# A change to a kernel

A Trainium2 kernel in raw Bass. Each change is traced through the code before it is run; then its result is given, and at the end why.

## The inputs

From the reference program:

~~~python
D_MODEL = 1024
BATCH = 1
SEQ = 512
DEPTH = 2
DEC_BATCH = 8
DEC_SEQ = 1
PAST_LEN = 4096
PAGE_SIZE = 128
N_META = 16
N_MIXERS = 2
N_RET_LAYERS = (DEPTH + 1) // 2
N_CONV_LAYERS = DEPTH // 2
RET_HEADS = 4
RET_DK = D_MODEL // RET_HEADS
RET_DV = 2 * RET_DK
RET_VDIM = RET_HEADS * RET_DV
RET_IN = 2 * D_MODEL + 2 * RET_VDIM
RET_CHUNK = 128
ROPE_BASE = 10000.0
CONV_DIM = D_MODEL
CONV_WIDTH = 3
D_FF = 2816
FFN_CONV_WIDTH = 3
NORM_EPS = 1e-6
GN_EPS = 1e-6
kernel_name = "retnet_shortconv_convffn_decoder_step"
_drawn_inputs = setup_inputs
def setup_inputs(seed: int = 0) -> dict:
    key = jax.random.key(seed)
    ks = jax.random.split(key, 20)
    nrm = jax.random.normal
    f32 = jnp.float32
    return {
        "x_prompt": nrm(ks[0], (BATCH, SEQ, D_MODEL), f32),
        "x_sample": nrm(ks[1], (DEC_BATCH, DEC_SEQ, D_MODEL), f32),
        "state_ret": 0.05 * nrm(ks[2], (N_RET_LAYERS, DEC_BATCH, RET_HEADS, RET_DK, RET_DV), f32),
        "state_conv": nrm(ks[3], (N_CONV_LAYERS, DEC_BATCH, CONV_WIDTH - 1, CONV_DIM), f32),
        "state_ffn": nrm(ks[4], (DEPTH, DEC_BATCH, FFN_CONV_WIDTH - 1, D_FF), f32),
        "meta_tokens": nrm(ks[5], (N_META, D_MODEL), f32),
        "norm_mix": 1.0 + 0.05 * nrm(ks[6], (DEPTH, D_MODEL), f32),
        "norm_ffn": 1.0 + 0.05 * nrm(ks[7], (DEPTH, D_MODEL), f32),
        "norm_final": 1.0 + 0.05 * nrm(ks[8], (D_MODEL,), f32),
        "w_ret_in": nrm(ks[9], (N_RET_LAYERS, D_MODEL, RET_IN), f32) * D_MODEL ** -0.5,
        "w_ret_out": nrm(ks[10], (N_RET_LAYERS, RET_VDIM, D_MODEL), f32) * RET_VDIM ** -0.5,
        "w_sc_in": nrm(ks[11], (N_CONV_LAYERS, D_MODEL, 3 * CONV_DIM), f32) * D_MODEL ** -0.5,
        "w_sc_conv": nrm(ks[12], (N_CONV_LAYERS, CONV_WIDTH, CONV_DIM), f32) * CONV_WIDTH ** -0.5,
        "w_sc_out": nrm(ks[13], (N_CONV_LAYERS, CONV_DIM, D_MODEL), f32) * CONV_DIM ** -0.5,
        "w_ffn_in": nrm(ks[14], (DEPTH, D_MODEL, 2 * D_FF), f32) * D_MODEL ** -0.5,
        "w_ffn_conv": nrm(ks[15], (DEPTH, FFN_CONV_WIDTH, D_FF), f32) * FFN_CONV_WIDTH ** -0.5,
        "b_ffn_conv": 0.02 * nrm(ks[16], (DEPTH, D_FF), f32),
        "w_ffn_out": nrm(ks[17], (DEPTH, D_FF, D_MODEL), f32) * D_FF ** -0.5,
    }
def setup_inputs(seed=0):
    import zlib
    import numpy as np
    out = dict(_drawn_inputs(seed))
    spreads = {}
    factors = {'b_ffn_conv': 3.849}
    for name, (base, spread) in spreads.items():
        noise = np.random.default_rng([zlib.crc32(name.encode()), seed]).standard_normal(out[name].shape)
        drawn = base * np.exp(spread * noise) if base else spread * noise
        out[name] = __import__('jax').numpy.asarray(drawn.astype(out[name].dtype))
    for name, factor in factors.items():
        out[name] = (out[name] * factor).astype(out[name].dtype)
    return out
~~~

## The kernel

This version passes the check below. Parts that the changes do not touch are left out, as marked.

~~~python
from contextlib import ExitStack
import numpy as np
import concourse.bass as bass
from concourse import mybir
F32 = mybir.dt.float32
F32R = mybir.dt.float32r
ACT = mybir.ActivationFunctionType
ALU = mybir.AluOpType
P = 128
D = 1024
KD = D // P
N_META, SEQ, NB = 16, 512, 8
TP = N_META + SEQ
T = TP + NB
HEADS, DK, DV = 4, 256, 512
VDIM = HEADS * DV
DFF = 2816
JF = DFF // P
PAST = 4096
EPS = 1e-6
BLK = [(128 * j, min(128, TP - 128 * j)) for j in range(5)]
CUT = 256
PCOL = [0, 256, 384, 656, 800]
PTOT = 824
N_LATE = TP - CUT
DEC_Q, DEC_ROW = N_LATE, 2 * N_LATE
DEC_STATE, DEC_TAIL, DEC_ALL = DEC_ROW + 5, DEC_ROW + 6, DEC_ROW + 30
TILE = 32
C_RET = 10
C_FFN = (10, 14)
N_RET = T - C_RET
N_SC = T - 12
UNIT = 1024
NR, NS = 2, 4
U_HEAD = 16
U_FFN_IN = [HEADS * U_HEAD, HEADS * U_HEAD + 44 + 22 + 24 + 8]
U_FFN_OUT = [u + 44 for u in U_FFN_IN]
U_SC_IN = U_FFN_OUT[0] + 22
U_SC_OUT = U_SC_IN + 24
U_ALL = U_FFN_OUT[1] + 22
X_SETUP = 0
PAIR_A, PAIR_B = (1, 2), (0, 3)
PAIRS = (PAIR_A, PAIR_B)
INNER = (1, 2, 3, 1)
DOWN = PAIR_A + PAIR_B
XW_RET = X_SETUP + 8 * HEADS
XW_FFN = [XW_RET + 8, XW_RET + 24]
XW_SC = XW_RET + 16
N_CONST = 9
QL_ZERO = N_CONST + 2
Z_AT = (2, 4, 7, 8)
SEED = 3
FIN_A = (0, 256)
FIN_B = (256, 520)
FIN_SQ = (0, 1, 3, 4)
FIN_STAT = (6, 1, 7)
FIN_ROWS_DVE = (1, 3, 4, 5)
FIN_ROWS_ACT = (1, 1, 2, 3)
FF_CONV, FF_BIAS, FF_ROWS = 32, 38, 40
D_MIX, D_FFN, D_FINAL, D_CONV, D_STATE, D_ROWS = 0, 2, 4, 5, 8, 24
def build(nc, io):
    ctx = ExitStack()
    def sem(name):
        return ctx.enter_context(nc.semaphore(name))
    def sb(name, shape, dt=F32, scope=ctx):
        return scope.enter_context(nc.sbuf_tensor(name, shape, dt))
    with ctx:
        X = sb("x_res", [P, KD, T])
        with ExitStack() as s0:
            YT = sb("y_t", [P, KD, 520], scope=s0)
        HH = sb("h_hi", [P, KD * T + P], F32R)
        HL = sb("h_lo", [P, KD * T + P], F32R)
        RAW = sb("w_raw", [P, NR, UNIT])
        WH = sb("w_hi", [P, NS, UNIT], F32R)
        WL = sb("w_lo", [P, NS, UNIT], F32R)
        TMP = sb("tmp", [P, 5, T])
        R = sb("rms", [P, T])
        RN = sb("rms_rows", [P, 5])
        CF = sb("ffn_consts", [P, JF, FF_ROWS])
        CD = sb("model_consts", [P, KD, D_ROWS])
        GF = [sb(f"ffn_last{l}", [P, 10, JF]) for l in range(2)]
        GC = sb("conv_last", [P, 10, KD])
        IDENT = sb("ident", [P, P])
        MEAN_D = sb("mean_d", [P, P])
        MEAN_V = sb("mean_v", [P, P])
        EPST = sb("eps", [P, 1])
        HT = sb("h_tail", [P, KD, TILE])
        SEEDT = sb("seed", [P, 8])
        MIX = sb("mix_gain", [P, KD])
        SEL = sb("row_sum", [P, NB])
        KM = TMP[:].rearrange("p a n -> p (a n)")[:, 0:2 * DV]
        KV = TMP[:].rearrange("p a n -> p (a n)")[:, 2 * T:2 * T + 2 * DV]
        VT = TMP[:, 4, 0:P]
        PS = ctx.enter_context(nc.psum_tensor("ps", [P, 8, 512], F32))
        VSCR = nc.dram_tensor("v_scratch", (NB, DV), F32, kind="Internal").ap()
        with ExitStack() as s1:
            SQ = sb("x_squares", [P, KD, T], scope=s1)
        with ExitStack() as s2:
            with ExitStack() as s3:
                VB = sb("v_bcast", [P, NB, DV], scope=s3)
            ZRH = sb("ret_z_hi", [P, 4, N_RET], F32R, scope=s2)
            ZRL = sb("ret_z_lo", [P, 4, N_RET], F32R, scope=s2)
            S = sb("states", [P, NB, 2 * DV], scope=s2)
            O = sb("q_k_or_out", [P, 4, T], scope=s2)
            Q, K = O[:, 0:2, :], O[:, 2:4, :]
            V = sb("v_rows", [P, 5, DV], scope=s2)
            KN = sb("k_rows", [P, 5, DK], scope=s2)
            G = sb("gate", [P, 4 * N_RET], scope=s2)
            PR = sb("scores", [P, PTOT], scope=s2)
            OS = sb("dec_out_rows", [P, DV], scope=s2)
            QG = sb("dec_q", [P, 2, NB], scope=s2)
            QM = sb("dec_q_spread", [P, 2, 96], scope=s2)
            KD8 = sb("dec_k", [P, 2, NB], scope=s2)
            DEC = sb("decay", [P, DEC_ALL], scope=s2)
            QL = sb("late_q_decayed", [P, 2, N_LATE + NB], scope=s2)
            COS = sb("cos_r", [P, T], scope=s2)
            SIN = sb("sin_r", [P, T], scope=s2)
        with ExitStack() as s4:
            ZH = sb("z_hi", [P, JF, N_SC], F32R, scope=s4)
            ZL = sb("z_lo", [P, JF, N_SC], F32R, scope=s4)
        with ExitStack() as s5:
            YN = sb("y_rows", [P, 4, D], scope=s5)
            YS = sb("y_samples", [P, KD, NB], scope=s5)
# ... lines 124 to 131 left out
        vb_in = [sem(f"vb_in{half}") for half in range(2)]
        head_stored, rows_seen = sem("head_stored"), sem("rows_seen")
        const_ready = sem("const_ready")
        unit_done = sem("unit_done")
        mix_in = sem("mix_in")
        part_in = [sem(f"first_part_in{n}") for n in range(2)]
        part_hi, part_lo = sem("first_part_hi"), sem("first_part_lo")
        qk_scaled = sem("qk_scaled")
        h_tail, tail_read, v_tail = sem("h_tail"), sem("v_tail_raw_read"), sem("v_tail")
        v_acc = sem("v_block_done")
        stat_done, rows_stat = sem("stat_done"), sem("rows_stat")
        score_done, knat_done, kv_done = sem("score_done"), sem("knat_done"), sem("kv_done")
        mid_done, mid_ready, ql_ready = sem("mid_kv_done"), sem("mid_kv_ready"), sem("late_q_ready")
        inner_done, samp_done, ot_done = sem("inner_done"), sem("samp_done"), sem("ot_done")
        gstat_done, gate2_done = sem("gstat_done"), sem("gate2_done")
        down_done = sem("down_done")
        hi_ready = sem("hi_ready")
        h_hi, h_sq, rstd, rows_rstd = sem("h_hi_ready"), sem("h_sq"), sem("rstd"), sem("rows_rstd")
        v_ready, kn_ready, kv_ready = sem("v_ready"), sem("kn_ready"), sem("kv_ready")
        samp_kv, o_ready, os_ready = sem("samp_kv"), sem("o_ready"), sem("os_ready")
        o_sq, g_std, g_silu, z_hi = sem("o_sq"), sem("g_std"), sem("g_silu"), sem("ret_z_hi_ready")
        conv_some, ff_silu, ff_hi = sem("conv_some"), sem("ff_silu"), sem("ff_hi")
        warm, y_ready = sem("warm"), sem("y_ready")
        lo_ready = sem("lo_ready")
        x_written, prep_step, cr_ready = sem("x_written"), sem("prep_step"), sem("cos_r_ready")
# ... lines 157 to 169 left out
        def spans(w):
            w0 = w + (-w) % 4
            at = 0 if w0 == w else 512 - w0
            return ((0, at, w0), (1, 0, 2 * w - w0))
        def halves(ap, a=2):
            if a == 2 and spans(ap.shape[-1] // 2)[0][1]:
                return ap
            return ap.rearrange("p (a n) -> p a n", a=a)
        def slot(s, w):
            at = spans(w)[0][1]
            if at:
                return PS[:].rearrange("p b n -> p (b n)")[:, 1024 * s + at:1024 * s + at + 2 * w]
            return PS[:, 2 * s:2 * s + 2, 0:w]
        def h_cols(t, k, c, n):
            return t[:, k * T + c:k * T + c + n]
# ... lines 185 to 187 left out
        def _(pool):
            pool.memset(IDENT[:], 0.0).then_inc(const_ready, 1)
            pool.memset(MEAN_D[:], 1.0 / D).then_inc(const_ready, 1)
            pool.memset(MEAN_V[:], 1.0 / DV).then_inc(const_ready, 1)
            pool.memset(EPST[:], EPS).then_inc(const_ready, 1)
            pool.memset(HH[:, KD * T:].bitcast(F32), 0.0).then_inc(const_ready, 1)
            pool.memset(HL[:, KD * T:].bitcast(F32), 0.0).then_inc(const_ready, 1)
            pool.memset(HT[:], 0.0).then_inc(const_ready, 1)
            pool.memset(TMP[:, 3, 0:NB], 0.0).then_inc(const_ready, 1)
            pool.wait_ge(const_ready, 1)
            pool.affine_select(out=IDENT[:], in_=IDENT[:], compare_op=ALU.not_equal, fill=1.0, base=0,
                               pattern=[[-1, P]], channel_multiplier=1).then_inc(const_ready, 1)
            pool.memset(SEEDT[:, 0:1], 0.0).then_inc(unit_done, NS)
            pool.memset(SEEDT[:, 1:2], 0.0).then_inc(hi_ready, NR)
            pool.memset(SEEDT[:, 2:3], 0.0).then_inc(lo_ready, NR)
            pool.memset(SEEDT[:, 3:4], 0.0).then_inc(up_read, SEED)
            pool.memset(SEEDT[:, 4:5], 0.0).then_inc(sc_read, SEED)
            pool.memset(QM[:], 0.0).then_inc(const_ready, 1)
            pool.memset(QL[:, :, N_LATE:], 0.0).then_inc(const_ready, 1)
            pool.wait_ge(ys_out, 1)
            pool.dma_start(io["y_sample"], YS[:].rearrange("p k b -> p (k b)")).then_inc(ys_sent, 16)
        @block.sync
        def _(sp):
            def load(c, m=0, i=0):
                need = m * i + (c + 1)
                sp.wait_ge(hi_ready, need)
                sp.wait_ge(lo_ready, need)
                if c == U_SC_IN + 4:
                    sp.sem_inc(head_stored, 1)
                src = w_all[bass.ds(m * i + c, 1)].rearrange("o p n -> (o p) n")
                sp.dma_start(RAW[:, c % NR, :], src).then_inc(raw_in[c % NR], 16)
            def in_heads(h, n):
                if 6 <= n <= 9:
                    sp.wait_ge(tail_read, 4 * h + (n - 5))
                load(n, U_HEAD, h)
            def x_tile(k):
                sp.dma_start(X[:, k, :], io["x_all"][:, k, :]).then_inc(x_in[k], 16)
# ... lines 225 to 241 left out
            def head(h, first):
# ... lines 243 to 246 left out
                else:
                    sp.wait_ge(s_upd, NB * h)
                sp.dma_start(DEC[:], io["decay"][h]).then_inc(dec_in, 16)
                for b in range(NB):
                    if not first:
# ... lines 252 to 255 left out
                for n in range(7, 11):
                    in_heads(h, n)
                sp.wait_ge(v_tail, 4 * h + 4)
                sp.dma_start(VSCR, V[16:24, 4, :]).then_inc(v_sent, 16)
                sp.wait_ge(v_sent, 16 * h + 16)
# ... lines 261 to 277 left out
            def ffn_units(l):
                with sp.Fori(0, JF // 2) as i:
                    for n in range(4):
                        load(U_FFN_IN[l] + n, 4, i)
                for n in range(22):
                    load(U_FFN_OUT[l] + n)
                    if n == 4:
                        sp.wait_ge(gf_kept, JF * (l + 1))
                        sp.dma_start(io["ffn_last"][l], GF[l][:].rearrange("p t j -> p (t j)")).then_inc(sent, 16)
# ... lines 287 to 303 left out
        def _(pe):
            mm = pe.matmul
            def three(s, w, lhs, xh, xl, first, last):
                wh, wl = lhs
                for n, (a, b) in enumerate(((wh, xh), (wh, xl), (wl, xh))):
                    lo = 0
                    for half, at, n_col in spans(w):
                        out = mm(PS[:, 2 * s + half, at:at + n_col], a, b[:, lo:lo + n_col],
                                 start=first and n == 0, stop=last and n == 2)
                        lo += n_col
                return out
            def unit_ready(c, m=0, i=0):
                pe.wait_ge(lo_ready, m * i + (NR + c + 1))
            def lhs_pair(c, kk, e):
                lo = kk * 256 + e * P
                return WH[:, c % NS, lo:lo + P], WL[:, c % NS, lo:lo + P]
            def pair_of_k(c0, slots, c, w, m=0, i=0, h_ready=None, between=None):
                for half in range(2):
# ... lines 322 to 331 left out
                    out.then_inc(unit_done, 1)
            def statistic(s, ones, src, w):
                lo = 0
                for half, at, n_col in spans(w):
                    out = mm(PS[:, 2 * s + half, at:at + n_col], ones[:], src[:, lo:lo + n_col], start=True, stop=True)
                    lo += n_col
                return out
            def norm_statistic(norm, x_all, n):
                pe.wait_ge(ss_sum, 7 * (norm + 1))
                pe.wait_ge(x_written, x_all)
                statistic(3, MEAN_D, TMP[:, 2, 0:n], n // 2).then_inc(stat_done, 1)
            def first_qk():
                pe.wait_ge(const_ready, 2)
                for _ in range(10):
                    mm(PS[:, 7, 0:P], MEAN_D[:], MEAN_D[:], start=True, stop=True)
                pe.wait_ge(const_ready, N_CONST)
                for k in range(KD):
                    if k < 2:
# ... lines 350 to 369 left out
            def head(h, first, last):
# ... lines 371 to 377 left out
                def v_tail_part(n):
                    for kk in range(2):
                        k = 2 * (n - 4) + kk
                        for c in range(4):
                            out = mm(PS[TILE * c:TILE * c + TILE, 0, 0:P], HT[:, k, :], RAW[:, n % NR, kk * DV + c * P:kk * DV + c * P + P],
                                     start=k == 0, stop=k == KD - 1)
                    out.then_inc(tail_read, 1)
# ... lines 385 to 410 left out
                for j, (m0, mn) in enumerate(BLK):
# ... lines 412 to 414 left out
                    if j in (3, 4):
                        out.then_inc(knat_done, 1)
                where = [(2, 0), (4, 0), (5, 0), (0, 0), (0, 144)]
                for j, (m0, mn) in enumerate(BLK):
                    if j == 0:
                        pe.wait_ge(v_ready, 3 * h + 2)
                        pe.wait_ge(v_some, 2 * h + 1)
                    elif j == 1:
                        pe.wait_ge(v_ready, 3 * h + 3)
                    elif j == 2:
                        pe.wait_ge(v_some, 2 * h + 2)
                    for e in range(2):
                        bank, at = where[j]
                        rows, m1 = (24, T) if j == 4 else (mn, CUT if j < 2 else TP)
                        out = mm(PS[0:rows, bank, at:at + m1 - m0], K[:, e, m0:m0 + rows], Q[:, e, m0:m1], start=e == 0, stop=e == 1)
                    if j in (0, 2, 4):
                        out.then_inc(score_done, 1)
                pe.wait_ge(kn_ready, 5 * h + 5)
                pe.wait_ge(v_tail, 4 * h + 4)
                for js in ((0, 1), (2, 3, 4)):
                    for e in range(2):
                        if js[0] == 2:
                            pe.wait_ge(mid_ready, 2 * h + e + 1)
                        for j in js:
                            mn = BLK[j][1]
                            out = mm(PS[:, 6 + e, :], KN[0:mn, j, e * P:(e + 1) * P], V[0:mn, j, :], start=j in (0, 2), stop=j in (1, 4))
                        if js[0] == 0:
                            out.then_inc(mid_done, 1)
                out.then_inc(kv_done, 1)
                pe.wait_ge(qm_ready, 3 * h + 3)
                for b0 in (0, 4):
                    for c in range(4):
                        pe.wait_ge(s_in[b0 + c], 16 * h + 16)
                    for e in range(2):
                        for c in range(4):
                            at = (b0 + c) * NB
                            out = mm(PS[TILE * c:TILE * c + TILE, 1, :], QM[:, e, at:at + TILE], S[:, b0 + c, e * DV:(e + 1) * DV],
                                     start=b0 == 0 and e == 0, stop=b0 == 4 and e == 1)
                out.then_inc(samp_done, 1)
                pe.wait_ge(p_ready, 5 * h + 5)
                pe.wait_ge(ql_ready, 2 * h + 2)
                pe.wait_ge(const_ready, QL_ZERO)
                for dt in range(4):
                    if dt == 2:
# ... lines 459 to 477 left out
                for dt in range(4):
                    row = mm(PS[:, 0, dt * NB:(dt + 1) * NB], OS[:, dt * P:(dt + 1) * P], SEL[:],
                             start=True, stop=True)
                row.then_inc(ot_done, 1)
                def gate_part(u, slots, kk, e):
                    k = 4 * (u % 2) + kk
                    return three(slots[e], N_RET // 2, lhs_pair(u, kk, e), h_cols(HH, k, C_RET, N_RET),
                                 h_cols(HL, k, C_RET, N_RET), k == 0, k == KD - 1)
# ... lines 486 to 539 left out
                def body(i, first):
                    if first:
                        pe.wait_ge(x_written, x_all - 2)
                        pair_of_k(c0, PAIR_A, u0, w, h_ready=8 * norm, between=lambda: norm_statistic(norm, x_all, n_in))
                        pe.wait_ge(rstd, norm + 1)
                    else:
                        pe.wait_ge(up_read, 2 * i + (JF * l + SEED))
                        pair_of_k(c0, PAIR_A, u0, w, 4, i)
                        pe.wait_ge(gate_read, 2 * i + JF * l)
                    pair_of_k(c0 + 2, PAIR_B, u0 + 2, wo, 4, i)
# ... lines 550 to 553 left out
                def down(t, c, j, kk, only=None):
                    at = kk * 512 + t * P
                    wh, wl = WH[:, c % NS, at:at + P], WL[:, c % NS, at:at + P]
                    for q, (a, z) in enumerate(((wh, ZH), (wh, ZL), (wl, ZH))):
                        lo = 0
                        for half, to, n_col in parts:
                            if only in (None, half):
                                out = mm(PS[:, 2 * DOWN[t] + half, to:to + n_col], a, z[:, j, lo:lo + n_col],
                                         start=j == 0 and q == 0, stop=j == JF - 1 and q == 2)
                            lo += n_col
                    return out
# ... lines 565 to 588 left out
            def final(down):
                def finish(half):
                    for t in range(4):
                        for v in (9, 10):
                            if half == 0 and t == 0:
                                unit_ready(U_FFN_OUT[1] + 11 + v)
                            for kk in range(2):
                                out = down(t, U_FFN_OUT[1] + 11 + v, 2 * v + kk, kk, half)
                        out.then_inc(fin_acc, 1)
                        yield t
                def row_squares(tile, half, first=False, last=False):
                    for b in (2 * half, 2 * half + 1):
                        out = mm(PS[:, FIN_STAT[half], 300 + b:301 + b], TMP[:, tile, b * P:b * P + P], MEAN_D[:, 0:1],
                                 start=first and b == 2 * half, stop=last and b == 2 * half + 1)
                    return out
                def sample_squares(tile, first=False, last=False):
                    return mm(PS[:, FIN_STAT[2], 308:316], MEAN_D[:], TMP[:, tile, SEQ:SEQ + NB], start=first, stop=last)
                def y_rows(bank, b, ks):
                    for k in ks:
                        out = pe.transpose(PS[:, bank, (k % 4) * P:(k % 4 + 1) * P], YT[:, k, b * P:b * P + P], IDENT[:])
                    out.then_inc(fin_t, 1)
# ... lines 610 to 630 left out
                pe.wait_ge(fin_sq, 8)
                row_squares(FIN_SQ[3], 1, last=True).then_inc(fin_stat, 1)
                pe.wait_ge(fin_root, 1)
                y_rows(6, 1, range(4, 8))
# ... lines 635 to 638 left out
                sample_squares(FIN_SQ[2])
                sample_squares(FIN_SQ[3], last=True).then_inc(fin_stat, 1)
                pe.wait_ge(fin_y, 8)
                y_rows(3, 2, range(4, 8))
# ... lines 643 to 683 left out
        def _(act):
# ... lines 685 to 688 left out
            def split_hi(c, m=0, i=0):
                act.wait_ge(unit_done, m * i + (c + 1))
                rounds = c // NR + 1
                act.wait_ge(raw_in[c % NR], (16 * m // NR) * i + 16 * rounds)
                fn(WH[:, c % NS, :], RAW[:, c % NR, :], ACT.Copy).then_inc(hi_ready, 1)
            def norm_tile(k, norm, c, n, g):
                if g is not None:
                    fn(h_cols(HH, k, c, n), X[:, k, c:c + n], ACT.Copy, scale=CD[:, k, g:g + 1]).then_inc(h_hi, 1)
                else:
                    fn(YT[:, k, :], X[:, k, c:c + n], ACT.Copy, scale=CD[:, k, D_FINAL:D_FINAL + 1]).then_inc(y_ready, 1)
                if k >= 2:
                    act.wait_ge(ss_sum, 7 * norm + k - 1)
                fn(TMP[:, k % 2, 0:n], X[:, k, c:c + n], ACT.Square).then_inc(h_sq, 1)
            def root(s, w, dst, done):
                fn(dst, slot(s, w), ACT.Sqrt, bias=EPST[:]).then_inc(done, 1)
            act.wait_ge(const_ready, N_CONST)
            fn(SEEDT[:, 7:8], EPST[:], ACT.Square).then_inc(warm, 1)
            def first_part(n):
                act.wait_ge(part_in[n], 16)
                fn(WH[:, 0, 256 * n:256 * n + 256], RAW[:, 0, 256 * n:256 * n + 256], ACT.Copy).then_inc(part_hi, 1)
            def round_x(k):
                act.wait_ge(x_in[k], 16)
                fn(h_cols(HH, k, 0, T), X[:, k, :], ACT.Copy, scale=MIX[:, k:k + 1]).then_inc(h_hi, 1)
            def square_x(k):
                fn(SQ[:, k, :], X[:, k, :], ACT.Square).then_inc(h_sq, 1)
# ... lines 714 to 719 left out
            act.wait_ge(raw_in[0], 16)
            fn(WH[:, 0, 512:], RAW[:, 0, 512:], ACT.Copy).then_inc(hi_ready, 1)
            round_x(2)
            round_x(3)
# ... lines 724 to 744 left out
            def head(h, first, last):
                for n in range(2 if first else 0, 5):
                    split_hi(n + NS, U_HEAD, h)
                act.wait_ge(rn_ready, 2)
                act.wait_ge(tail_read, 4 * h + 4)
                if first:
                    act.wait_ge(prep_step, 12)
                fn(VT, PS[:, 0, 0:P], ACT.Copy, scale=RN[:, 4:5]).then_inc(v_ready, 1)
                for b in (0, 2):
                    act.wait_ge(v_acc, 3 * h + b + 1)
                    fn(V[:, b, :], PS[:, 2 + b, :], ACT.Copy, scale=RN[:, b:b + 1]).then_inc(v_ready, 1)
                act.wait_ge(dec_in, 16 * h + 16)
                act.wait_ge(knat_done, 2 * h + 1)
                for j, (m0, mn) in enumerate(BLK):
                    if j == 4:
                        act.wait_ge(knat_done, 2 * h + 2)
                    src = PS[0:mn, (6, 6, 7, 7, 1)[j], (j % 2) * DK:(j % 2 + 1) * DK]
                    fn(KN[0:mn, j, :], src, ACT.Copy, scale=DEC[0:mn, DEC_ROW + j:DEC_ROW + j + 1]).then_inc(kn_ready, 1)
                for n in range(5, 7):
                    split_hi(n + NS, U_HEAD, h)
                for e in range(2):
                    act.wait_ge(mid_done, 2 * h + e + 1)
                    fn(KM[:, e * DV:(e + 1) * DV], PS[:, 6 + e, :], ACT.Copy).then_inc(mid_ready, 1)
                split_hi(7 + NS, U_HEAD, h)
                def outer(b):
                    if b in (0, NB // 2):
                        act.wait_ge(vb_in[b // (NB // 2)], 16 * h + 16)
                    if b >= 2:
                        act.wait_ge(s_upd, 8 * h + (b - 1))
                    for e in range(2):
                        at = (b % 2) * 1024 + e * DV
                        fn(G[:, at:at + DV], VB[:, b, :], ACT.Copy, scale=KD8[:, e, b:b + 1]).then_inc(samp_kv, 1)
                act.wait_ge(samp_done, h + 1)
                fn(OS[:], PS[:, 1, :], ACT.Copy).then_inc(os_ready, 1)
                outer(0)
                outer(1)
                for dt in range(4):
                    outer(dt + 2)
                    act.wait_ge(inner_done, 4 * h + (dt + 1))
                    at = 1024 * INNER[dt] + CUT
                    fn(O[:, dt, :], PS[:].rearrange("p b n -> p (b n)")[:, at:at + T], ACT.Copy).then_inc(o_ready, 1)
                outer(6)
                outer(7)
# ... lines 788 to 795 left out
                def silu(t):
                    act.wait_ge(g_lin, 4 * h + (t + 1))
                    g = G[:, t * N_RET:(t + 1) * N_RET]
                    fn(g, g, ACT.Silu).then_inc(g_silu, 1)
                def z_round(dt):
                    act.wait_ge(z_mul, 8 * h + Z_AT[dt])
                    fn(ZRH[:, dt, :], O[:, dt, C_RET:], ACT.Copy).then_inc(z_hi, 1)
                silu(0)
                silu(1)
# ... lines 805 to 823 left out
            for b in range(NB):
                act.wait_ge(s_out[b], 16 * HEADS)
            def ffn(l, norm_no):
                c0, n_in = C_FFN[l], T - C_FFN[l]
                n_out, u0 = n_in - 2, U_FFN_IN[l]
                def body(i, first):
# ... lines 830 to 834 left out
                    for t in range(2):
                        act.wait_ge(up_read, 2 * i + (JF * l + SEED + t + 1))
                        j = 2 * i + t
                        fn(TMP[:, 2 + t, 0:n_out - NB], TMP[:, t, 0:n_out - NB], ACT.Identity,
                           bias=CF[:, bass.ds(j, 1), FF_BIAS + l], scale=CF[:, bass.ds(j, 1), FF_CONV + 3 * l]).then_inc(conv_some, 1)
                        fn(TMP[:, 2 + t, n_out - NB:n_out], CF[:, bass.ds(j, 1), 16 * l:16 * l + NB].rearrange("p o b -> p (o b)"),
                           ACT.Copy).then_inc(conv_some, 1)
                    split_hi(u0 + 2 + NS, 4, i)
                    for t in range(2):
# ... lines 844 to 846 left out
                    for t in range(2):
                        act.wait_ge(ff_mul, 2 * i + (JF * l + t + 1))
                        fn(ZH[:, bass.ds(2 * i + t, 1), 0:n_out].rearrange("p o n -> p (o n)"), TMP[:, 2 + t, 0:n_out],
                           ACT.Copy).then_inc(ff_hi, 1)
                body(0, True)
                with act.Fori(1, JF // 2) as i:
                    body(i, False)
            def down_norm(l, norm_no, c, n, g):
                for m in range(22):
                    if m % 11 == 10 and (g is not None or m == 10):
                        for k in range(4 * (m // 11), 4 * (m // 11) + 4):
                            act.wait_ge(x_written, XW_FFN[l] - 8 + k + 1)
                            norm_tile(k, norm_no, c, n, g)
                    c_u = U_FFN_OUT[l] + m + NS
                    if c_u < U_ALL:
                        split_hi(c_u)
            ffn(0, 1)
            down_norm(0, 2, 12, N_SC, D_MIX + 1)
            def sc_body(i, first):
                for pair in range(2):
# ... lines 867 to 871 left out
                    for t in range(2):
                        j = 4 * i + 2 * pair + t
                        act.wait_ge(sc_read, 12 * i + (SEED + 6 * pair + 3 + t))
                        fn(TMP[:, 2 + t, 2:N_SC - NB], TMP[:, t, 0:N_SC - NB - 2], ACT.Copy,
                           scale=CD[:, bass.ds(j, 1), D_CONV]).then_inc(conv_some, 1)
                        fn(TMP[:, 2 + t, N_SC - NB:N_SC], CD[:, bass.ds(j, 1), D_STATE:D_STATE + NB].rearrange("p o b -> p (o b)"),
                           ACT.Copy).then_inc(conv_some, 1)
                    for n in range(4, 6):
                        split_hi(U_SC_IN + NS + 6 * pair + n, 12, i)
                    for t in range(2):
                        act.wait_ge(sc_read, 12 * i + (SEED + 6 * pair + 5 + t))
                        fn(ZH[:, bass.ds(4 * i + 2 * pair + t, 1), 2:].rearrange("p o n -> p (o n)"), TMP[:, 2 + t, 2:N_SC],
                           ACT.Copy).then_inc(ff_hi, 1)
            sc_body(0, True)
            with act.Fori(1, 2) as i:
# ... lines 887 to 896 left out
            def fin_square(half, t):
                c0, c1 = (FIN_A, FIN_B)[half]
                act.wait_ge(fin_x, 4 * half + t + 1)
                if half == 0 and t < 2:
                    act.wait_ge(ss_sum, 31)
                fn(TMP[:, FIN_SQ[t], c0:c1], X[:, 4 + t, 16 + c0:16 + c1], ACT.Square).then_inc(fin_sq, 1)
            def fin_scale(half, t):
                c0, c1 = (FIN_A, FIN_B)[half]
                fn(YT[:, 4 + t, c0:c1], X[:, 4 + t, 16 + c0:16 + c1], ACT.Copy, scale=CD[:, 4 + t, D_FINAL:D_FINAL + 1]).then_inc(fin_y, 1)
            def fin_rows(b, half, bank):
                fn(YN[:, b, 512 * half:512 * half + 512], PS[:, bank, :], ACT.Copy, scale=RN[:, b:b + 1]).then_inc(rows_act, 1)
# ... lines 908 to 931 left out
        def _(dve):
            tt, ts, stt = dve.tensor_tensor, dve.tensor_scalar, dve.scalar_tensor_tensor
            def split_lo(c, m=0, i=0):
                dve.wait_ge(hi_ready, m * i + (NR + c + 1))
                tt(WL[:, c % NS, :], RAW[:, c % NR, :], WH[:, c % NS, :].bitcast(F32), ALU.subtract).then_inc(lo_ready, 1)
            def norm_tile(k, norm, c, n, g):
                if g is not None:
                    dve.wait_ge(h_hi, 8 * norm + k + 1)
                    stt(h_cols(HL, k, c, n), X[:, k, c:c + n], CD[:, k, g:g + 1], h_cols(HH, k, c, n).bitcast(F32),
                        ALU.mult, ALU.subtract).then_inc(h_lo, 1)
                dve.wait_ge(h_sq, 8 * norm + k + 1)
                if k == 1:
                    tt(TMP[:, 2, 0:n], TMP[:, 0, 0:n], TMP[:, 1, 0:n], ALU.add).then_inc(ss_sum, 1)
                elif k > 1:
                    dve.wait_ge(ss_sum, 7 * norm + k - 1)
                    tt(TMP[:, 2, 0:n], TMP[:, 2, 0:n], TMP[:, k % 2, 0:n], ALU.add).then_inc(ss_sum, 1)
            dve.wait_ge(const_ready, N_CONST)
            for r in (0, 4):
                dve.tensor_copy(SEL[:, r:r + 4], IDENT[:, r:r + 3 * TILE + 4:TILE + 1]).then_inc(sel_ready, 1)
            def first_part(n):
                dve.wait_ge(part_hi, n + 1)
                at = slice(256 * n, 256 * n + 256)
                tt(WL[:, 0, at], RAW[:, 0, at], WH[:, 0, at].bitcast(F32), ALU.subtract).then_inc(part_lo, 1)
            def rest_x(k):
                dve.wait_ge(x_in[k], 16)
                dve.wait_ge(h_hi, k + 1)
                stt(h_cols(HL, k, 0, T), X[:, k, :], MIX[:, k:k + 1], h_cols(HH, k, 0, T).bitcast(F32),
                    ALU.mult, ALU.subtract).then_inc(h_lo, 1)
            def sum_x(k):
                dve.wait_ge(h_sq, k + 1)
                if k > 1:
                    dve.wait_ge(ss_sum, k - 1)
                tt(TMP[:, 2, :], SQ[:, 0, :] if k == 1 else TMP[:, 2, :], SQ[:, k, :], ALU.add).then_inc(ss_sum, 1)
# ... lines 965 to 969 left out
            dve.wait_ge(hi_ready, NR + 1)
            tt(WL[:, 0, 512:], RAW[:, 0, 512:], WH[:, 0, 512:].bitcast(F32), ALU.subtract).then_inc(lo_ready, 1)
            rest_x(2)
            rest_x(3)
# ... lines 974 to 1004 left out
            def prepare_all():
                dve.wait_ge(ffn_in, 16)
                for l in range(2):
                    st = CF[:, :, 16 * l:16 * l + 16].rearrange("p j (b r) -> p j r b", r=2)
                    w0 = FF_CONV + 3 * l
                    prepare(CF[:, :, 16 * l:16 * l + NB], st[:, :, 0, :], st[:, :, 1, :], CF[:, :, w0:w0 + 1],
                            CF[:, :, w0 + 1:w0 + 2], CF[:, :, FF_BIAS + l:FF_BIAS + l + 1], JF)
                st = CD[:, :, D_STATE:D_STATE + 16].rearrange("p j (b r) -> p j r b", r=2)
                prepare(CD[:, :, D_STATE:D_STATE + NB], st[:, :, 0, :], st[:, :, 1, :], CD[:, :, D_CONV:D_CONV + 1],
                        CD[:, :, D_CONV + 1:D_CONV + 2], None, KD)
            split_lo(NS)
            dve.wait_ge(tab_in, 32)
            def first_scale():
                dve.wait_ge(rstd, 1)
                dve.reciprocal(R[:], R[:]).then_inc(r_ready, 1)
                dve.wait_ge(rows_rstd, 2)
                dve.reciprocal(RN[:], RN[:]).then_inc(rn_ready, 2)
                dve.wait_ge(r_ready, 1)
                for t in (Q, K):
                    for e in range(2):
                        tt(t[:, e, :], t[:, e, :], R[:], ALU.mult).then_inc(qk_scaled, 1)
                tt(COS[:], COS[:], R[:], ALU.mult).then_inc(cr_ready, 1)
                tt(SIN[:], SIN[:], R[:], ALU.mult).then_inc(cr_ready, 1)
            def head(h, first, last):
                def rotate(dst, slots, scale, at):
                    p0, p1 = slot(slots[0], T // 2), slot(slots[1], T // 2)
                    t0, t1 = TMP[:, 0, :], TMP[:, 1, :]
                    for out, src, tab in ((dst[:, 0, :], p0, COS), (t0, p1, SIN), (dst[:, 1, :], p0, SIN), (t1, p1, COS)):
                        stt(halves(out), src, scale, halves(tab[:]), ALU.mult, ALU.mult).then_inc(rope, 1)
                    dve.wait_ge(rope, 12 * h + (at + 4))
                    tt(dst[:, 0, :], dst[:, 0, :], t0, ALU.subtract).then_inc(rope, 1)
                    tt(dst[:, 1, :], dst[:, 1, :], t1, ALU.add).then_inc(rope, 1)
                if not first:
# ... lines 1038 to 1053 left out
                if first:
                    prepare_all()
                    dve.wait_ge(qk_scaled, 4)
                dve.wait_ge(const_ready, N_CONST + 1)
                dve.wait_ge(dec_in, 16 * h + 16)
                dve.tensor_copy(KD8[:], K[:, :, TP:T]).then_inc(qm_ready, 1)
                ts(QG[:], Q[:, :, TP:T], DEC[:, DEC_STATE:DEC_STATE + 1], None, ALU.mult).then_inc(qm_ready, 1)
                dve.wait_ge(qm_ready, 3 * h + 2)
                dve.tensor_copy(QM[:, :, 0:NB * NB:NB + 1], QG[:]).then_inc(qm_ready, 1)
                split_lo(NS + 4, U_HEAD, h)
                dve.wait_ge(v_ready, 3 * h + 1)
                for c in range(4):
                    dve.tensor_copy(V[0:24, 4, c * P:(c + 1) * P], VT[TILE * c:TILE * c + 24, :]).then_inc(v_tail, 1)
                dve.wait_ge(rn_ready, 2)
                dve.wait_ge(v_acc, 3 * h + 2)
                ts(V[:, 1, :], PS[:, 3, :], RN[:, 1:2], None, ALU.mult).then_inc(v_some, 1)
                dve.wait_ge(unit_done, U_HEAD * h + (NS + 8))
                ts(V[:, 3, :], PS[:, 5, :], RN[:, 3:4], None, ALU.mult).then_inc(v_some, 1)
                dve.wait_ge(score_done, 3 * h + 1)
                tt(PR[:, PCOL[0]:PCOL[1]], PS[:, 2, 0:CUT], DEC[:, 0:CUT], ALU.mult).then_inc(p_ready, 1)
                dve.wait_ge(score_done, 3 * h + 2)
                tt(PR[:, PCOL[1]:PCOL[2]], PS[:, 4, 0:P], DEC[:, 0:P], ALU.mult).then_inc(p_ready, 1)
                tt(PR[:, PCOL[2]:PCOL[3]], PS[:, 5, 0:N_LATE], DEC[:, 0:N_LATE], ALU.mult).then_inc(p_ready, 1)
                dve.wait_ge(score_done, 3 * h + 3)
                tt(PR[:, PCOL[3]:PCOL[4]], PS[:, 0, 0:144], DEC[:, 0:144], ALU.mult).then_inc(p_ready, 1)
                tt(PR[0:24, PCOL[4]:PTOT], PS[0:24, 0, 144:168], DEC[0:24, DEC_TAIL:DEC_ALL], ALU.mult).then_inc(p_ready, 1)
                for e in range(2):
                    tt(QL[:, e, 0:N_LATE], Q[:, e, CUT:TP], DEC[:, DEC_Q:DEC_ROW], ALU.mult).then_inc(ql_ready, 1)
                for n in range(5, 8):
                    split_lo(NS + n, U_HEAD, h)
                def channel_sum(cols, at, dts):
                    acc = TMP[:, 4, cols.start - C_RET:cols.stop - C_RET]
                    for dt in dts:
                        if dt > 1:
                            dve.wait_ge(o_sum, 6 * h + (at + dt - 1))
                        tt(acc, O[:, 0, cols] if dt == 1 else acc, O[:, dt, cols], ALU.add).then_inc(o_sum, 1)
                def update(b):
                    if b == 0:
                        dve.wait_ge(samp_done, h + 1)
                    dve.wait_ge(s_in[b], 16 * h + 16)
                    dve.wait_ge(samp_kv, 16 * h + (2 * b + 2))
                    at = (b % 2) * 1024
                    stt(S[:, b, :], S[:, b, :], DEC[:, DEC_STATE:DEC_STATE + 1], G[:, at:at + 1024], ALU.mult, ALU.add).then_inc(s_upd, 1)
                dve.wait_ge(kv_done, h + 1)
                dve.wait_ge(mid_ready, 2 * h + 2)
# ... lines 1099 to 1105 left out
                channel_sum(prompt, 0, (3,))
                dve.wait_ge(ot_done, h + 1)
                tt(O[:, :, TP:T], O[:, :, TP:T], PS[:, 0, 0:32].rearrange("p (d b) -> p d b", b=NB), ALU.add).then_inc(ot_read, 1)
                dve.wait_ge(ot_read, h + 1)
# ... lines 1110 to 1112 left out
                for dt in range(5):
                    if dt < 4:
                        tt(halves(O[:, dt, C_RET:]), halves(O[:, dt, C_RET:]), slot(3, N_RET // 2), ALU.subtract).then_inc(o_cent, 1)
                    if dt >= 2:
                        dve.wait_ge(o_sq, 4 * h + dt)
# ... lines 1118 to 1123 left out
                def gate_linear(t):
                    tt(halves(G[:, t * N_RET:(t + 1) * N_RET]), slot((PAIR_A + PAIR_B)[t], N_RET // 2), halves(R[:, C_RET:]),
                       ALU.mult).then_inc(g_lin, 1)
                def normalise(dt):
                    tt(O[:, dt, C_RET:], O[:, dt, C_RET:], TMP[:, 4, 0:N_RET], ALU.mult).then_inc(z_mul, 1)
                def z_product(dt):
                    dve.wait_ge(g_silu, 4 * h + (dt + 1))
                    dve.wait_ge(z_mul, 8 * h + (1, 3, 5, 6)[dt])
                    tt(O[:, dt, C_RET:], O[:, dt, C_RET:], G[:, dt * N_RET:(dt + 1) * N_RET], ALU.mult).then_inc(z_mul, 1)
                def z_rest(dt):
                    dve.wait_ge(z_hi, 4 * h + (dt + 1))
                    tt(ZRL[:, dt, :], O[:, dt, C_RET:], ZRH[:, dt, :].bitcast(F32), ALU.subtract).then_inc(z_lo, 1)
                dve.wait_ge(unit_done, U_HEAD * h + (NS + 10))
                dve.wait_ge(s_upd, NB * h + NB)
# ... lines 1138 to 1316 left out
            def fin_add(half, t):
                c0, c1 = (FIN_A, FIN_B)[half]
                at = 256 if half == 0 else 0
                dve.wait_ge(fin_acc, 4 * half + t + 1)
                x = X[:, 4 + t, 16 + c0:16 + c1]
                tt(x, x, PS[:, 2 * DOWN[t] + half, at:at + c1 - c0], ALU.add).then_inc(fin_x, 1)
            def fin_sums(half, t):
                c0, c1 = (FIN_A, FIN_B)[half]
                dve.wait_ge(fin_sq, 4 * half + t + 1)
                if t == 0:
                    dve.wait_ge(ss_sum, 31)
                else:
                    dve.wait_ge(fin_sum, 3 * half + t)
                acc = TMP[:, 2, c0:c1]
                tt(acc, acc, TMP[:, FIN_SQ[t], c0:c1], ALU.add).then_inc(fin_sum, 1)
            def fin_rows(b, half, bank):
                ts(YN[:, b, 512 * half:512 * half + 512], PS[:, bank, :], RN[:, b:b + 1], None, ALU.mult).then_inc(rows_dve, 1)
# ... lines 1334 to 1386 left out
    def put(u, block):
        rows, cols = block.shape
        units[u] = block.reshape(rows // P, P, cols).transpose(1, 0, 2).reshape(P, UNIT)
# ... lines 1390 to 1415 left out
def feature_major(rows):
    n, width = rows.shape
    return rows.reshape(n, width // P, P).transpose(2, 1, 0)
_INS = ["state_ret", "state_conv", "state_ffn"]
_OUTS = [("y_prompt", (1, SEQ, D)), ("y_sample", (P, KD * NB)), ("ret_p", (1, 1, HEADS, DK, DV)),
         ("ret_s", (1, NB, HEADS, DK, DV)), ("ffn_last", (2, P, 10 * JF)), ("conv_last", (P, 10 * KD)),
         ("ffn_s0", (2, NB, DFF)), ("conv_s0", (NB, D))]
def kernel(**inputs):
# ... lines 1424 to 1437 left out
    for name, a in given.items():
        a = np.ascontiguousarray(a)
        arrays[f"in_{name}_dram"] = a
        io[name] = nc.dram_tensor(f"in_{name}_dram", a.shape, mybir.dt.from_np(a.dtype), kind="ExternalInput").ap()
    for name, shape in _OUTS:
        io[name] = nc.dram_tensor(f"out_{name}_dram", shape, F32, kind="ExternalOutput").ap()
# ... lines 1444 to 1453 left out
~~~

## The check

Each version is built for the chip and then run in the instruction-level simulator with its race detector on. The run must end, and the outputs must be finite and agree with the reference within bounds. A version can fail by a data race, a semaphore race, a deadlock, NaN or inf, wrong values, a read of memory that it has not written, or a refusal by the build. The simulator fills memory that was never written with NaN and refuses most reads of bytes that still belong to an earlier tile.

## Change 1, to the kernel above

~~~diff
--- before.py
+++ after.py
@@ -47,7 +47,8 @@
 XW_FFN = [XW_RET + 8, XW_RET + 24]
 XW_SC = XW_RET + 16
 N_CONST = 9
-QL_ZERO = N_CONST + 2
+STACK_ZERO = N_CONST + 3
+QL_ZERO = N_CONST + 4
 Z_AT = (2, 4, 7, 8)
 SEED = 3
 FIN_A = (0, 256)
@@ -104,9 +105,12 @@
             O = sb("q_k_or_out", [P, 4, T], scope=s2)
             Q, K = O[:, 0:2, :], O[:, 2:4, :]
             V = sb("v_rows", [P, 5, DV], scope=s2)
-            KN = sb("k_rows", [P, 5, DK], scope=s2)
+            KN = sb("k_rows", [P, 4, DK], scope=s2)
+            KT = sb("k_tail_stack", [P, DK], F32R, scope=s2)
             G = sb("gate", [P, 4 * N_RET], scope=s2)
             PR = sb("scores", [P, PTOT], scope=s2)
+            with ExitStack() as s6:
+                VS = sb("v_tail_stack", [P, DV], F32R, scope=s6)
             OS = sb("dec_out_rows", [P, DV], scope=s2)
             QG = sb("dec_q", [P, 2, NB], scope=s2)
             QM = sb("dec_q_spread", [P, 2, 96], scope=s2)
@@ -141,6 +145,7 @@
         v_acc = sem("v_block_done")
         stat_done, rows_stat = sem("stat_done"), sem("rows_stat")
         score_done, knat_done, kv_done = sem("score_done"), sem("knat_done"), sem("kv_done")
+        kt_hi, kt_lo, vs_hi, vs_lo = sem("k_tail_hi"), sem("k_tail_lo"), sem("v_tail_hi"), sem("v_tail_lo")
         mid_done, mid_ready, ql_ready = sem("mid_kv_done"), sem("mid_kv_ready"), sem("late_q_ready")
         inner_done, samp_done, ot_done = sem("inner_done"), sem("samp_done"), sem("ot_done")
         gstat_done, gate2_done = sem("gstat_done"), sem("gate2_done")
@@ -203,6 +208,8 @@
             pool.memset(SEEDT[:, 3:4], 0.0).then_inc(up_read, SEED)
             pool.memset(SEEDT[:, 4:5], 0.0).then_inc(sc_read, SEED)
             pool.memset(QM[:], 0.0).then_inc(const_ready, 1)
+            pool.memset(KT[:].bitcast(F32), 0.0).then_inc(const_ready, 1)
+            pool.memset(VS[:].bitcast(F32), 0.0).then_inc(const_ready, 1)
             pool.memset(QL[:, :, N_LATE:], 0.0).then_inc(const_ready, 1)
             pool.wait_ge(ys_out, 1)
             pool.dma_start(io["y_sample"], YS[:].rearrange("p k b -> p (k b)")).then_inc(ys_sent, 16)
@@ -429,15 +436,19 @@
                         out = mm(PS[0:rows, bank, at:at + m1 - m0], K[:, e, m0:m0 + rows], Q[:, e, m0:m1], start=e == 0, stop=e == 1)
                     if j in (0, 2, 4):
                         out.then_inc(score_done, 1)
-                pe.wait_ge(kn_ready, 5 * h + 5)
-                pe.wait_ge(v_tail, 4 * h + 4)
+                pe.wait_ge(kn_ready, 4 * h + 4)
                 for js in ((0, 1), (2, 3, 4)):
                     for e in range(2):
                         if js[0] == 2:
                             pe.wait_ge(mid_ready, 2 * h + e + 1)
-                        for j in js:
-                            mn = BLK[j][1]
-                            out = mm(PS[:, 6 + e, :], KN[0:mn, j, e * P:(e + 1) * P], V[0:mn, j, :], start=j in (0, 2), stop=j in (1, 4))
+                        for j in js[:2]:
+                            out = mm(PS[:, 6 + e, :], KN[:, j, e * P:(e + 1) * P], V[:, j, :], start=j in (0, 2), stop=j == 1)
+                        if js[0] == 2:
+                            pe.wait_ge(kt_hi, 2 * h + 2)
+                            pe.wait_ge(kt_lo, h + 1)
+                            pe.wait_ge(vs_hi, 2 * h + 2)
+                            pe.wait_ge(vs_lo, h + 1)
+                            out = mm(PS[:, 6 + e, :], KT[0:96, e * P:(e + 1) * P], VS[0:96, :], start=False, stop=True)
                         if js[0] == 0:
                             out.then_inc(mid_done, 1)
                 out.then_inc(kv_done, 1)
@@ -755,11 +766,16 @@
                     fn(V[:, b, :], PS[:, 2 + b, :], ACT.Copy, scale=RN[:, b:b + 1]).then_inc(v_ready, 1)
                 act.wait_ge(dec_in, 16 * h + 16)
                 act.wait_ge(knat_done, 2 * h + 1)
-                for j, (m0, mn) in enumerate(BLK):
-                    if j == 4:
-                        act.wait_ge(knat_done, 2 * h + 2)
-                    src = PS[0:mn, (6, 6, 7, 7, 1)[j], (j % 2) * DK:(j % 2 + 1) * DK]
-                    fn(KN[0:mn, j, :], src, ACT.Copy, scale=DEC[0:mn, DEC_ROW + j:DEC_ROW + j + 1]).then_inc(kn_ready, 1)
+                for j in range(4):
+                    src = PS[:, (6, 6, 7, 7)[j], (j % 2) * DK:(j % 2 + 1) * DK]
+                    fn(KN[:, j, :], src, ACT.Copy, scale=DEC[:, DEC_ROW + j:DEC_ROW + j + 1]).then_inc(kn_ready, 1)
+                act.wait_ge(knat_done, 2 * h + 2)
+                act.wait_ge(const_ready, STACK_ZERO)
+                for at in (0, 64):
+                    fn(KT[at:at + 16, :], PS[0:16, 1, 0:DK], ACT.Copy, scale=DEC[0:16, DEC_ROW + 4:DEC_ROW + 5]).then_inc(kt_hi, 1)
+                act.wait_ge(v_tail, 4 * h + 4)
+                for at in (0, 32):
+                    fn(VS[at:at + 16, :], V[0:16, 4, :], ACT.Copy).then_inc(vs_hi, 1)
                 for n in range(5, 7):
                     split_hi(n + NS, U_HEAD, h)
                 for e in range(2):
@@ -1077,6 +1093,11 @@
                 dve.wait_ge(score_done, 3 * h + 3)
                 tt(PR[:, PCOL[3]:PCOL[4]], PS[:, 0, 0:144], DEC[:, 0:144], ALU.mult).then_inc(p_ready, 1)
                 tt(PR[0:24, PCOL[4]:PTOT], PS[0:24, 0, 144:168], DEC[0:24, DEC_TAIL:DEC_ALL], ALU.mult).then_inc(p_ready, 1)
+                dve.wait_ge(kt_hi, 2 * h + 2)
+                stt(KT[32:48, :], PS[0:16, 1, 0:DK], DEC[0:16, DEC_ROW + 4:DEC_ROW + 5], KT[0:16, :].bitcast(F32),
+                    ALU.mult, ALU.subtract).then_inc(kt_lo, 1)
+                dve.wait_ge(vs_hi, 2 * h + 2)
+                tt(VS[64:80, :], V[0:16, 4, :], VS[0:16, :].bitcast(F32), ALU.subtract).then_inc(vs_lo, 1)
                 for e in range(2):
                     tt(QL[:, e, 0:N_LATE], Q[:, e, CUT:TP], DEC[:, DEC_Q:DEC_ROW], ALU.mult).then_inc(ql_ready, 1)
                 for n in range(5, 8):
~~~

### Trace

1. Hunks in order.
 - Constants: `STACK_ZERO = 12`, and `QL_ZERO` goes from 11 to 13.
 - Buffers: `KN` shrinks to 4 blocks. `KT` [128, 256] F32R is new in `s2`. `VS` [128, 512] F32R is new in `s6`, which closes before `OS`.
 - Semaphores: `kt_hi`, `kt_lo`, `vs_hi`, `vs_lo` are new.
 - Pool: two memsets go between those of `QM` and `QL`.
 - PE: the `kn_ready` wait becomes `4 * h + 4`, the direct `v_tail` wait goes, and block 4 becomes one matmul on `KT[0:96]`, `VS[0:96]` into banks 6 and 7.
 - ACT: four `KN` copies, two `KT` copies from bank 1, two `VS` copies.
 - DVE: `KT[32:48]` and `VS[64:80]` are written after the five `PR` products.

2. Constant counts. The first eight memsets and `affine_select` give 9. `QM` gives 10, `KT` 11, `VS` 12, `QL` 13. The DVE wait `N_CONST + 1` still means `QM`; `STACK_ZERO` covers both stacks and `QL_ZERO` covers `QL`. All printed increments come from Pool and have a single order of instructions, so the numbers agree.

3. Space. Old `KN` took 5·256·4 = 5120 B. New `KN` takes 4096 B and `KT` 1024 B, the same sum, so `G` and `PR` keep their addresses. `VS` takes 2048 B and is released at once; `OS` also takes 2048 B and lands on those bytes. The total does not grow.

4. Does an older overlay reach the new buffers during setup? `SQ` takes 8·536·4 = 17152 B from the base of the `s2` region. `ZRH` and `ZRL` take 16832 B, `S` runs to 49600, `O` to 58176, `V` to 68416, `KN` to 72512. `KT` runs from 72512 to 73536, then `G` to 81952, `PR` to 85248, `VS` to 87296. The squares end at 17152, far below. `ZL` spans 46112 to 92224 and covers both, but belongs to the feed-forward part, after all heads.

5. Arithmetic of the stack. `BLK[4]` is (512, 16). `KT` rows 0-15 hold the high part, 32-47 the low part, 64-79 the high part. `VS` rows 0-15 and 32-47 hold high, 64-79 low. The contraction gives hi·hi + lo·hi + hi·lo, the three-product form of `three`. The omitted lo·lo term is tiny. Each remainder subtracts the rounded value from the same scaled source.

6. Are the filler rows 16-31, 48-63 and 80-95 zero in every head? In head 0 both memsets give zero. `fn(OS[:], PS[:, 1, :], ...)` then overwrites all `VS` bytes, and nothing clears them. In heads 1 to 3 the `VS` filler rows hold head h-1's sample rows. `KT` is not overlaid while the heads run, and its filler rows are never written after the memset, so each product is 0 times the old value. That needs finite values: the sample matmuls write four 32-row groups of bank 1, with `QM` slices ending at 56 + 32 = 88 of 96 columns, so all 128 rows are written. The contribution is exactly zero. Rows 96-127 are not read.

7. Is the `OS`/`VS` overlay ordered? Head 0: the `VS` matmuls precede the sample matmuls on PE. Matmuls complete in program order by the Trainium skill's tensor engine page, so `samp_done` shows the `VS` reads finished; ACT waits `samp_done, h + 1` before writing `OS`. DVE's read and write of `VS` came before `vs_lo`, which PE waited for. Head 1: ACT waits `tail_read, 4 * h + 4` = 8, raised by PE matmuls behind head 0's `OS` readers. The new `VS` writes follow it. Both directions are ordered.

8. `KT` reuse. ACT in head 1 waits `knat_done` 4. Those matmuls follow head 0's last `KT` matmul, itself behind `kt_lo` 1, so PE's and DVE's reads are over.

9. Bank 1. ACT reads it twice and raises `kt_hi` to 2h+2. DVE waits for that before its own read, so the readers do not collide. The score products use banks 2, 4, 5 and 0. PE next writes bank 1 in the sample part, behind `kt_lo, h + 1`. For h = 3 the values are 8 and 4, matching two and one increments per head.

10. Banks 6 and 7. PE starts the first pair after `kn_ready` 4h+4, hence after all four ACT reads of those banks. The fourth head needs 16 and gets 16. Group flags: block 0 start, block 1 stop; block 2 start, block 3 neither, stack stop. `mid_ready` still protects the intermediate copy.

11. The removed `v_tail` wait. ACT waits `v_tail, 4 * h + 4` before `vs_hi`, and PE waits `vs_hi, 2 * h + 2`, so later uses of `V[:, 4]` remain ordered. `V` blocks 0 to 3 are covered by `v_ready` 3h+3 and `v_some` 2h+2 in the score part.

12. Could ACT's new wait close a cycle? DVE produces `v_tail` after `split_lo(NS + 4)` and `v_ready` 3h+1. ACT has already issued `split_hi` for n = 4 and the `VT` copy. DVE's waits for `kt_hi` and `vs_hi` need only `knat_done`, the memsets and `v_tail`. ACT then splits units 8+1 and 8+2 of the head: load 10 needs `lo_ready` 11, which is the rest of unit 8, done before `v_tail`. Unit 11 needs the rest of unit 9, which DVE makes after the new instructions; ACT has by then copied the middle sums. PE's first sums do not need `kt_lo`. No cycle appears; the hidden lines of `head` are not judged.

13. Operand rules. DVE's `stt` has one PSUM tensor, one SBUF tensor and a scalar, all starting at partition 0; `tt` has two SBUF inputs starting at 0. Outputs start at 32 and 64, and the passing code already moves data between quadrants in the `VT` copies. GpSimd touches only SBUF. Both matmul operands are F32R, N is 512 and the output is one bank. One open point is that `OS` writes plain float32 into bytes later read as F32R. The Trainium skill does not say whether a builder check follows such an overlay; the value is multiplied by zero.

14. `DEC` is reloaded after `s_upd, NB * h`; DVE's new read precedes those updates, and ACT's reads precede `kt_hi`. `V[0:16, 4]` is rewritten by DVE only after ACT's next `VT` copy, so ACT's read is over.

15. Weighing: no fault was found. The riskiest access is PE's read of `VS[0:96]` in head 1, whose filler rows hold old `OS` data; the memset of `KT`, not overlaid while the heads run, neutralises it, and `act.wait_ge(tail_read, 4 * h + 4)` orders the reuse. The remaining doubt is a builder rule on F32R data or an unseen line. The forecast is a pass.

Verdict before the run: it passes the check (chance of passing: 83 in 100).

### Result

The version read memory that it had not written, or went out of bounds.

~~~text
RuntimeError: Attempt to read data for sbuf tensor v_tail_stack (id: 40) accessed memory that's potentially conflicting with
  - dec_out_rows (line 67, 
~~~

## Trying a fix

The message names a read of `v_tail_stack` (id 40) against `dec_out_rows`, that is `VS` against `OS`; it is cut after "line 67". `VS` is released when `s6` closes, so `OS` takes the same 2048 bytes per partition. Pool zeroes `VS` once. In head 0 `fn(OS[:], PS[:, 1, :], ACT.Copy)` overwrites all of it. In head 1 only rows 0-15, 32-47 and 64-79 are rewritten, yet the matmul reads `VS[0:96, :]`: rows 16-31, 48-63 and 80-95 still belong to `OS`. Zeros in `KT` do not make that read legal. The change's single memset with the `s6` overlay set this off. The repair must zero `VS` in every head, after the `OS` readers and before the copies. A separate buffer would add 2048 bytes. `KT` shares no bytes with a buffer used while the heads run, so it needs nothing.

~~~diff
--- before.py
+++ after.py
@@ -48,6 +48,6 @@
 XW_SC = XW_RET + 16
 N_CONST = 9
-STACK_ZERO = N_CONST + 3
-QL_ZERO = N_CONST + 4
+STACK_ZERO = N_CONST + 2
+QL_ZERO = N_CONST + 3
 Z_AT = (2, 4, 7, 8)
 SEED = 3
@@ -147,4 +147,5 @@
         score_done, knat_done, kv_done = sem("score_done"), sem("knat_done"), sem("kv_done")
         kt_hi, kt_lo, vs_hi, vs_lo = sem("k_tail_hi"), sem("k_tail_lo"), sem("v_tail_hi"), sem("v_tail_lo")
+        vs_zero = sem("v_tail_zero")
         mid_done, mid_ready, ql_ready = sem("mid_kv_done"), sem("mid_kv_ready"), sem("late_q_ready")
         inner_done, samp_done, ot_done = sem("inner_done"), sem("samp_done"), sem("ot_done")
@@ -210,5 +211,4 @@
             pool.memset(QM[:], 0.0).then_inc(const_ready, 1)
             pool.memset(KT[:].bitcast(F32), 0.0).then_inc(const_ready, 1)
-            pool.memset(VS[:].bitcast(F32), 0.0).then_inc(const_ready, 1)
             pool.memset(QL[:, :, N_LATE:], 0.0).then_inc(const_ready, 1)
             pool.wait_ge(ys_out, 1)
@@ -775,4 +775,5 @@
                     fn(KT[at:at + 16, :], PS[0:16, 1, 0:DK], ACT.Copy, scale=DEC[0:16, DEC_ROW + 4:DEC_ROW + 5]).then_inc(kt_hi, 1)
                 act.wait_ge(v_tail, 4 * h + 4)
+                act.wait_ge(vs_zero, h + 1)
                 for at in (0, 32):
                     fn(VS[at:at + 16, :], V[0:16, 4, :], ACT.Copy).then_inc(vs_hi, 1)
@@ -1079,4 +1080,5 @@
                 split_lo(NS + 4, U_HEAD, h)
                 dve.wait_ge(v_ready, 3 * h + 1)
+                dve.memset(VS[:].bitcast(F32), 0.0).then_inc(vs_zero, 1)
                 for c in range(4):
                     dve.tensor_copy(V[0:24, 4, c * P:(c + 1) * P], VT[TILE * c:TILE * c + 24, :]).then_inc(v_tail, 1)
~~~

DVE's memset makes every row of `VS` current in each head. It follows the previous head's `kv_done` and `ot_done` waits, so PE's reads of `VS` and `OS` are over. ACT's `vs_zero` wait orders the copies, and `vs_hi` carries that order to PE and DVE. Removing Pool's memset avoids an unordered pair of writes; `KT` is then count 11 and `QL` 12. No cycle or space is added. The risks are left-out lines and a later fault that the first one hid. Chance of passing: 88 in 100.

The patched version passed the check.

The run confirms that the refusal is gone and the counts agree; it was not run on a chip. The patch cures the fault, stack and overlay kept. It gives up Pool's one-time clearing for a DVE memset before the `v_tail` copies. "The repair must zero `VS` in every head" is too strong: head 0 could keep Pool's memset, and a separate buffer, cleared once, would also end the mixed read if its 2048 bytes per partition fit. The removed memset and the `vs_zero` wait were not tested alone.

## Why change 1 failed

The deciding rule is the check's: a matmul's read of bytes that still belong to another tile is refused, whatever they are multiplied by. Before the change, block 4 read `KN[0:mn, j, ...]` and `V[0:mn, j, :]`, 16 rows that were written in the same head, so no filler row was read.

By the code only the checker objects: the matching `KT` rows stay zero from their memset and `OS` holds finite sums, so each stale product is zero. No chip run shows this. So by the code the patch changes no sum: it makes the filler rows `VS`'s own again, which is what the check asks. The cut message names the two buffers but neither the head nor the rows; those follow from the printed writers.

The trace in hindsight. Step 6 reached the exact place: "`fn(OS[:], PS[:, 1, :], ...)` then overwrites all `VS` bytes, and nothing clears them". It then closed the question with "The contribution is exactly zero". That answers whether values are right, not whether the read is allowed.

Step 7 proved the order of the overlay's accesses, which is sound but leaves ownership of the 48 unwritten rows untouched. Step 13 came back to the overlay, asked only about F32R, and dismissed it again by the zero factor. Step 15 named this very read as the riskiest access and again let the zero rows of `KT` neutralise it.

Listing the writers of `VS[0:96]` in head 1, 16 + 16 + 16 rows of 96, beside the one-time memset would have settled it. The patched version adds the missing writer. The address sums of steps 3 and 4 and the counts of step 2 hold on recount.

To carry over. When a buffer shares bytes with another and is reused in a loop, list for the second trip which rows of each read were rewritten under that name since the other buffer's last write. Zeros in the other matmul operand keep the value right if the stale data is finite, but do not make the read acceptable to this check.
